# A change to a kernel

A Trainium2 kernel in Tile for eight cores. Each change is traced through the code before it is run; then its result is given, and at the end why.

## The inputs

From the reference program:

~~~python
D_MODEL = 1024
BATCH = 1
SEQ = 1024
DEPTH = 1
GRID_W = 64
CTX_LEN = 256
N_HEADS = 8
N_KV_HEADS = 2
HEAD_DIM = 128
Q_GROUP = N_HEADS // N_KV_HEADS
ATTN_WIDTH = N_HEADS * HEAD_DIM
KV_WIDTH = N_KV_HEADS * HEAD_DIM
ROPE_AXIS_DIM = HEAD_DIM // 2
ROPE_THETA = 10000.0
Q_BLOCK = 128
D_HYENA = D_MODEL // 2
HYENA_ORDER = 2
FILTER_EMB_DIM = 33
FILTER_HIDDEN = 64
FILTER_INNER = 2
DECAY_TARGET = 1e-2
FAST_DECAY_PCT = 0.3
SLOW_DECAY_PCT = 1.5
N_BRANCHES = 2
D_FF = 2816
CONV_W = 3
RMS_EPS = 1e-6
PROJ_WIDTH = ATTN_WIDTH + 2 * KV_WIDTH + (HYENA_ORDER + 1) * D_HYENA + N_BRANCHES * D_MODEL
N_MOD = 6
kernel_name = 'hybrid_gqa_hyena_convffn_prefix_dit'
_first_inputs = setup_float32
~~~

## The kernel

This version passes the check below. Parts that the changes do not touch are left out, as marked.

~~~python
import math
from contextlib import ExitStack
import numpy as np
import ml_dtypes
import concourse.bass as bass
from concourse import mybir
from concourse.kernels.custom_comms.operand import DstId, remote_transfer
from concourse.libnrt import PhysicalAddress, get_dma_mask_from_physical, logical_to_physical_core_id
from concourse.kernels.custom_comms.mesh import tile_mesh_allgather_device, tile_mesh_alltoall_device
AF = mybir.ActivationFunctionType
OP = mybir.AluOpType
AX = mybir.AxisListType
BF = mybir.dt.bfloat16
F32 = mybir.dt.float32
ET = mybir.EngineType
G8 = [list(range(8))]
MAGIC = 12582912.0
L = 1024
def input_shard_spec():
    m = ("core_a", "core_b", "hbm")
    return {"x": (None, m, None), "ctx": (None, m, None), "w_mod": (None, m, None), "c": (None, m), "c_ctx": (m,)}
def _consts():
# ... lines 23 to 39 left out
    slot = np.concatenate([idx, 1023 - idx])
# ... lines 41 to 47 left out
    cols = np.tile(np.arange(64), 16)
# ... lines 49 to 65 left out
def kernel(tc, ins, outs):
    nc = tc.nc
    V, S, T, P = nc.vector, nc.scalar, nc.tensor, nc.gpsimd
    K = {k: nc.inline_tensor(v, name="cst_" + k) for k, v in _consts().items()}
# ... lines 70 to 72 left out
    sb = es.enter_context(tc.sbuf_pool(name="sb", bufs=1))
    def tl(pool, shape, dt, name, tag=None, bufs=None):
        kw = {}
        if tag:
            kw["tag"] = tag
        if bufs:
            kw["bufs"] = bufs
        return pool.tile(shape, dt, name=name, **kw)
    ld = nc.sync.dma_start
    cnt = [0]
    def nxt_i():
        cnt[0] += 1
        return cnt[0]
# ... lines 86 to 88 left out
    def mmt(name, dt=F32, shape=None):
        return cur_ps[0].tile(shape or [128, 512], dt, name=name, tag="mm", bufs=cur_ps[1])
    es.enter_context(tc.manual_schedule(engines={ET.PE, ET.Activation, ET.DVE, ET.Pool, ET.SP}))
    es_mid = ExitStack()
    mid = es_mid.enter_context(tc.sbuf_pool(name="mid", bufs=1, side=None))
    def t4(name, shape=None):
        return mid.tile(shape or [128, 1024], F32, name=name, tag="t4", bufs=2)
    mhalf = sb.tile([128, 8], F32, name="mhalf")
    V.memset(mhalf[:], -0.5)
    warm = sb.tile([128, 1], F32, name="warm")
    crow = sb.tile([2, 128], BF, name="crow")
    ld(out=crow[0:1], in_=ins["c"][0:1, :])
    P.dma_start(out=crow[1:2], in_=ins["c_ctx"][:].unsqueeze(0))
    ident = sb.tile([128, 128], BF, name="ident")
    ald(out=ident[:], in_=K["ident"][:])
    wmod = mid.tile([128, 2048], BF, name="wmod", tag="F8")
    for j in range(4):
        (ald if j == 3 else ld)(out=wmod[:, 512 * j:512 * j + 512], in_=ins["w_mod"][0, :, 512 * j:512 * j + 512])
    prb = sb.tile([42, 128], BF, name="prb")
# ... lines 108 to 110 left out
    fw1b = mid.tile([64, 3, 64], BF, name="fw1b")
# ... lines 112 to 116 left out
    zT = mid.tile([33, 1024], F32, name="zT", tag="h8")
    P.dma_start(out=zT[:], in_=K["z"][:])
    S.activation(out=warm[:], in_=mhalf[:, 0:1], func=AF.Tanh)
    xb = sb.tile([128, 1024], BF, name="xb")
    ld(out=xb[:], in_=ins["x"][0])
    cxb = mid.tile([32, 1024], BF, name="cxb", tag="b2", bufs=4)
    ld(out=cxb[:], in_=ins["ctx"][0])
    prow = sb.tile([64, 128], BF, name="prow")
# ... lines 125 to 127 left out
    wkv = sb.tile([128, 8, 512], BF, name="wkv", tag="W10")
    for k in range(0, 8, 2):
        ld(out=wkv[:, k:k + 2], in_=ins["w_in"][0, 128 * k:128 * k + 256, 1024:1536].rearrange("(k p) c -> p k c", p=128))
    rope = mid.tile([128, 2, 128], F32, name="rope", tag="rope")
    ld(out=rope[:], in_=K["rope"][bass.ds(pid * 128, 128)])
    wn = mid.tile([128, 2, 128], BF, name="wn")
    ld(out=wn[:, 1], in_=ins["k_norm_w"][0:1].to_broadcast([128, 128]))
    ld(out=wn[:, 0], in_=ins["q_norm_w"][0:1].to_broadcast([128, 128]))
    brow = sb.tile([10, 512], BF, name="brow")
    ld(out=brow[0:10], in_=ins["b_in"][0].rearrange("(r c) -> r c", c=512))
    wq = sb.tile([128, 8, 1024], BF, name="wq", tag="B16")
# ... lines 139 to 145 left out
    whyt = mid.tile([128, 8, 192], BF, name="why", tag="why")
# ... lines 147 to 157 left out
    wout = mid.tile([64, 4, 64], BF, name="wout")
    ld(out=wout[:], in_=ins["filt_w_out"][0].rearrange("a (q c) -> a q c", q=4)[:, :, ch])
    dec = mid.tile([128, 8, 2, 64], BF, name="dec", tag="dec")
    ld(out=dec[:], in_=K["dec"][bass.ds(pid, 1)].rearrange("o p a b c -> (o p) a b c"))
    rot = mid.tile([128, 4, 2, 4], F32, name="rot")
    ld(out=rot[:], in_=K["rot"][:])
    skip = mid.tile([128, 2, 64], BF, name="skip")
    for o in range(2):
        ld(out=skip[:, o], in_=ins["hy_skip"][0, o:o + 1, ch].to_broadcast([128, 64]))
    dft = sb.tile([128, 2, 4, 512], BF, name="dft", tag="D0")
# ... lines 168 to 170 left out
    wmod2 = sb.tile([128, 4096], BF, name="wmod2", tag="D1")
# ... lines 172 to 174 left out
    for g in range(4):
        w = sb.tile([128, 8, 512], BF, name=f"wg{g}", tag=f"G{g}")
        for k in range(8):
            ld(out=w[:, k], in_=ins["w_in"][0, 128 * k:128 * k + 128, 3072 + 512 * g:3584 + 512 * g])
        wg.append(w)
    perm = sb.tile([128, 2, 128], BF, name="perm")
    ld(out=perm[:], in_=K["perm"][bass.ds(pid, 1)].rearrange("o p a b -> (o p) a b"))
    FC = 352
    fsl = bass.ds(pid * FC, FC)
    frow = sb.tile([10, FC], BF, name="frow")
    ld(out=frow[0:6], in_=ins["ffn_conv_w"][0].rearrange("j (a c) -> (j a) c", a=2)[:, fsl])
    ld(out=frow[6:8], in_=ins["ffn_conv_b"][0].rearrange("(a c) -> a c", a=2)[:, fsl])
    ld(out=frow[8:10], in_=ins["b_up"][0].rearrange("(a c) -> a c", a=2)[:, fsl])
    def bias_mm(dst, r, n, start, idt=ident, kr=10):
        T.matmul(dst, idt[0:kr, r:r + 1].to_broadcast([kr, n]), brow[0:kr, :], start=start, stop=not start)
    def rstd(dst, ss, n, inv):
        p = ss.shape[0]
        V.tensor_scalar(out=dst, in0=ss, scalar1=inv, scalar2=1e-6, op0=OP.mult, op1=OP.add)
        P.tensor_tensor(out=dst, in0=dst, in1=mhalf[0:p, 0:n], op=OP.pow)
    hp = []
    for g in range(2):
        hp.append(mid.tile([128, 1026], F32, name=f"hp{g}", tag=f"hp{g}"))
# ... lines 197 to 199 left out
    def warm_pe(n):
        for _ in range(n):
            T.matmul(junk_ps[:], ident[:], wmod[:, 0:512], start=True, stop=True)
    cps = mmt("cps", BF, [128, 1024])
    T.transpose(cps[:, 0:2], crow[:], ident[0:2, 0:2])
    cth = sb.tile([128, 4], F32, name="cth")
    S.activation(out=cth[:, 0:2], in_=cps[:, 0:2], func=AF.Tanh, scale=0.5)
    S.activation(out=warm[:], in_=mhalf[:, 0:1], func=AF.Sin)
    V.tensor_scalar(out=cth[:, 2:4], in0=cth[:, 0:2], scalar1=0.5, scalar2=0.5, op0=OP.mult, op1=OP.add)
    cT = sb.tile([128, 2], BF, name="cT")
    V.tensor_tensor(out=cT[:], in0=cps[:, 0:2], in1=cth[:, 2:4], op=OP.mult)
# ... lines 211 to 215 left out
    msb = sb.tile([128, 32], F32, name="msb")
    V.tensor_copy(out=msb[:], in_=mps[:, 0:32])
    fw1 = mid.tile([64, 3, 64], F32, name="fw1")
    hcol = sb.tile([128, 14], F32, name="hcol")
    fsc = mid.tile([64, 4], F32, name="fsc")
    def mlp_setup():
        V.tensor_copy(out=fw1[0:33, 0], in_=fw1b[0:33, 0])
        V.tensor_copy(out=fw1[:, 1:3], in_=fw1b[:, 1:3])
        php = mmt("php", BF, [128, 1024])
        T.transpose(php[:, 0:4], prh, ident[0:4, 0:4])
        V.tensor_copy(out=hcol[:, 0:4], in_=php[:, 0:4])
        V.tensor_scalar(out=fsc[:, 0:1], in0=hcol[0:64, 0:1], scalar1=1.0 / (2 * math.pi), scalar2=None, op0=OP.mult)
        V.tensor_tensor(out=fsc[:, 1:4], in0=hcol[0:64, 1:4], in1=fsc[:, 0:1].to_broadcast([64, 3]), op=OP.mult)
    hid = mid.tile([64, 1026], BF, name="hid")
    V.memset(hid[:, 513:514], 0.0)
    hid0 = mid.tile([64, 128], BF, name="hid0")
    V.memset(hid0[:], 0.0)
    mlp = {"x": zT}
    def mlp_mm(l):
        kk = 33 if l == 0 else 64
        cur = mlp["x"]
        mlp["ps"] = [mmt(f"fps{l}{n}") for n in range(2)]
        for n in range(2):
            T.matmul(mlp["ps"][n][0:64, :], fw1[0:kk, l], cur[0:kk, 512 * n:512 * n + 512], start=True, stop=True)
    def mlp_act(l):
        mlp["y"] = [mid.tile([64, 512], F32, name=f"fy{l}{n}", tag="fy", bufs=2) for n in range(2)]
        for n in range(2):
            S.activation(out=mlp["y"][n][:], in_=mlp["ps"][n][0:64, :], func=AF.Identity, scale=fsc[:, 0:1], bias=fsc[:, 1 + l:2 + l])
    def mlp_red(l, n):
        y = mlp["y"][n]
        y2 = mid.tile([64, 512], F32, name=f"fz{l}{n}", tag="fz", bufs=1)
        V.tensor_scalar(out=y2[:], in0=y[:], scalar1=MAGIC, scalar2=MAGIC, op0=OP.add, op1=OP.subtract)
        V.tensor_tensor(out=y[:], in0=y[:], in1=y2[:], op=OP.subtract)
    def mlp_sin(l, n):
        if n == 0:
            mlp["n"] = mid.tile([64, 1024], F32, name=f"fh{l}", tag=("F8", "h8")[l]) if l < 2 else None
        nxt = mlp["n"]
        dst = nxt[0:64, 512 * n:512 * n + 512] if l < 2 else hid[:, 514 * n:514 * n + 512]
        S.activation(out=dst, in_=mlp["y"][n][:], func=AF.Sin, scale=6.283185)
        if n:
            mlp["x"] = nxt
    mlp_setup()
    mall = sb.tile([128, 8, 32], F32, name="mall")
    st = sb.tile([128, 8], F32, name="st")
    xn = mid.tile([128, 1024], BF, name="xn", tag="b2", bufs=4)
    cxn = mid.tile([32, 1024], BF, name="cxn", tag="b2", bufs=4)
    col = sb.tile([128, 64], F32, name="col")
    with tc.collective(replica_groups=G8, shared_outs=[mall[:]], sems=1) as cc:
# ... lines 264 to 268 left out
        pcp = mmt("pcp", BF, [128, 1024])
        T.transpose(pcp[:, 0:64], prow[:], ident[0:64, 0:64])
        V.tensor_copy(out=col[:], in_=pcp[:, 0:64])
        V.tensor_scalar(out=xn[:], in0=xb[:], scalar1=st[:, 2:3], scalar2=None, op0=OP.mult)
        V.tensor_scalar(out=cxn[:], in0=cxb[:], scalar1=st[0:32, 3:4], scalar2=None, op0=OP.mult)
# ... lines 274 to 276 left out
        for k in range(8):
            T.transpose(xtp[k // 4][:, k % 4, :], xn[:, 128 * k:128 * k + 128], ident[:])
        for k in range(8):
            T.transpose(ctp[:, k, 0:32], cxn[:, 128 * k:128 * k + 128], ident[0:32, 0:32])
        mlp_mm(0)
        cc.wait_inc(cc.sems[0], 16, acquire=[mall[:]])
    hTx = [mid.tile([128, 4, 128], BF, name=f"hTx{i}") for i in range(2)]
    hTc = mid.tile([128, 8, 32], BF, name="hTc")
    mv = sb.tile([128, 2, 8, 2], F32, name="mv")
    mvf = mv[:].rearrange("p j k b -> p (j k) b")
    V.reduce_sum(out=mv[:].rearrange("p j k b -> p (j k b)"), in_=mall[:].rearrange("p r f -> p f r"), axis=AX.X)
    V.tensor_tensor(out=mvf, in0=mvf, in1=col[:, 16:32].unsqueeze(2).to_broadcast([128, 16, 2]), op=OP.add)
    A1 = sb.tile([128, 8, 2], F32, name="A1")
    V.scalar_tensor_tensor(out=A1[:], in0=mv[:, 1], scalar=1.0, in1=col[:, 0:8].unsqueeze(2).to_broadcast([128, 8, 2]), op0=OP.add, op1=OP.mult)
    for k in range(4):
        S.activation(out=hTx[1][:, k, :], in_=xtp[1][:, k, :], func=AF.Identity, scale=A1[:, 4 + k, 0:1], bias=mv[:, 0, 4 + k, 0:1])
        V.tensor_scalar(out=hTx[0][:, k, :], in0=xtp[0][:, k, :], scalar1=A1[:, k, 0:1], scalar2=mv[:, 0, k, 0:1], op0=OP.mult, op1=OP.add)
    htmp = mid.tile([128, 8, 32], F32, name="htmp", tag="fz", bufs=1)
    V.tensor_tensor(out=htmp[:], in0=ctp[:, :, 0:32], in1=A1[:, :, 1:2].to_broadcast([128, 8, 32]), op=OP.mult)
    V.tensor_tensor(out=hTc[:], in0=htmp[:], in1=mv[:, 0, :, 1:2].to_broadcast([128, 8, 32]), op=OP.add)
    hTall = [sb.tile([128, 8, 512], BF, name=f"hTall{i}", tag=f"A8{i}") for i in range(2)]
    hv = [hTall[k // 4][:].rearrange("p r (k t) -> p r k t", k=4)[:, :, k % 4] for k in range(8)]
    kva = sb.tile([128, 8, 640], BF, name="kva", tag="V10")
    kvown = mid.tile([128, 640], BF, name="kvown")
    TB = mid.tile([128, 2, 2, 128], F32, name="TB", tag="TB")
    def mk_tb(i, sc):
        V.scalar_tensor_tensor(out=TB[:, i, 0], in0=rope[:, 0], scalar=sc, in1=wn[:, i], op0=OP.mult, op1=OP.mult)
        rv = rope[:, 1].rearrange("p (a b) -> p a b", b=2)
        wv = wn[:, i].rearrange("p (a b) -> p a b", b=2)
        ov = TB[:, i, 1].rearrange("p (a b) -> p a b", b=2)
        for e in range(2):
            V.scalar_tensor_tensor(out=ov[:, :, e], in0=rv[:, :, e], scalar=sc, in1=wv[:, :, 1 - e], op0=OP.mult, op1=OP.mult)
    def rope_mul(src, nh, i, t):
        w = nh * 128
        t1, t2 = t[:, 0:w], t[:, 512:512 + w]
        V.tensor_tensor(out=t1.rearrange("p (h d) -> p h d", d=128), in0=src.rearrange("p (h d) -> p h d", d=128),
                        in1=TB[:, i, 0:1, :].to_broadcast([128, nh, 128]), op=OP.mult)
        s4 = src.rearrange("p (h a b) -> p h a b", h=nh, b=2)
        q4 = t2.rearrange("p (h a b) -> p h a b", h=nh, b=2)
        tb4 = TB[:, i, 1].rearrange("p (a b) -> p a b", b=2)
        for e in range(2):
            V.tensor_tensor(out=q4[:, :, :, e], in0=s4[:, :, :, 1 - e], in1=tb4[:, :, e].unsqueeze(1).to_broadcast([128, nh, 64]), op=OP.mult)
        return t1, t2
    def head_ss(src, dst, nh, p):
        for h in range(nh):
            junk = mid.tile([128, 128], BF, name=f"jk{nxt_i()}", tag="jk", bufs=1)
            S.activation(out=junk[0:p, :], in_=src[:, 128 * h:128 * h + 128], func=AF.Square, accum_out=dst[:, h:h + 1])
    qn = mid.tile([128, 1024], BF, name="qn", tag="b2", bufs=4)
    rq = mid.tile([128, 8], F32, name="rq")
    qss = mid.tile([128, 8], F32, name="qss")
    kss = mid.tile([128, 4], F32, name="kss")
    kcst = mid.tile([32, 4], F32, name="kcst")
    kn = mid.tile([128, 256], BF, name="kn")
    kcn = mid.tile([32, 512], BF, name="kcn")
    kcq = mid.tile([32, 256], F32, name="kcq", tag="X", bufs=1)
    with tc.collective(replica_groups=G8, shared_outs=[hTall[0][:], hTall[1][:], kva[:]], sems=2) as cc:
# ... lines 333 to 347 left out
        def q_mm(n):
            for k in range(8):
                T.matmul(qps[n][:], hTx[k // 4][:, k % 4, :], wq[:, k, 512 * n:512 * n + 512], start=(k == 0), stop=False)
            bias_mm(qps[n][:], n, 128, False, kr=10)
        tk = t4("tk")
        t1, t2 = rope_mul(kvps[:, 0:256], 2, 1, tk)
        head_ss(kvps[:, 0:256], kss[:, 0:2], 2, 128)
        S.activation(out=kvown[:, 256:512], in_=kvps[:, 256:512], func=AF.Copy)
        V.tensor_tensor(out=t1, in0=t1, in1=t2, op=OP.add)
# ... lines 357 to 361 left out
        V.tensor_tensor(out=kn[:].rearrange("p (h d) -> p h d", d=128), in0=t1.rearrange("p (h d) -> p h d", d=128),
                        in1=kss[:, 2:4].unsqueeze(2).to_broadcast([128, 2, 128]), op=OP.mult)
        rstd(kcst[:, 2:4], kcst[:, 0:2], 2, 1.0 / 128)
        V.tensor_tensor(out=kcq[:].rearrange("p (h d) -> p h d", d=128), in0=kvcps[0:32, 0:256].rearrange("p (h d) -> p h d", d=128),
                        in1=wn[0:32, 1:2, :].to_broadcast([32, 2, 128]), op=OP.mult)
        V.tensor_tensor(out=kcn[:, 0:256].rearrange("p (h d) -> p h d", d=128), in0=kcq[:].rearrange("p (h d) -> p h d", d=128),
                        in1=kcst[:, 2:4].unsqueeze(2).to_broadcast([32, 2, 128]), op=OP.mult)
        mlp_mm(1)
        ktp = mmt("ktp", BF, [128, 1024])
        for h in range(2):
            T.transpose(ktp[:, 128 * h:128 * h + 128], kn[:, 128 * h:128 * h + 128], ident[:])
        for h in range(4):
            T.transpose(ktp[:, 256 + 32 * h:288 + 32 * h], kcn[:, 128 * h:128 * h + 128], ident[0:32, 0:32])
        V.tensor_copy(out=kvown[:, 0:256], in_=ktp[:, 0:256])
        V.tensor_copy(out=kvown[:, 512:640], in_=ktp[:, 256:384])
# ... lines 377 to 381 left out
        mk_tb(0, 128.0 ** -0.5)
        qsb, tq = t4("qsb"), t4("tq")
        def q_copy(n):
            S.activation(out=qsb[:, 512 * n:512 * n + 512], in_=qps[n][:], func=AF.Copy)
        qpend = {}
        def q_post(n, part):
            sl = slice(512 * n, 512 * n + 512)
            if part == 0:
                qpend[n] = rope_mul(qsb[:, sl], 4, 0, tq)
            else:
                t1, t2 = qpend[n]
                V.tensor_tensor(out=qn[:, sl], in0=t1, in1=t2, op=OP.add)
        def q_rms(n):
            head_ss(qsb[:, 512 * n:512 * n + 512], qss[:, 4 * n:4 * n + 4], 4, 128)
            rstd(rq[:, 4 * n:4 * n + 4], qss[:, 4 * n:4 * n + 4], 4, 1.0 / 128)
        qT = mid.tile([128, 1024], BF, name="qT", tag="b2", bufs=4)
        def q_T(n):
            qtp = mmt(f"qtp{n}", BF, [128, 1024])
            for h in range(4 * n, 4 * n + 4):
                T.transpose(qtp[:, 128 * (h % 4):128 * (h % 4) + 128], qn[:, 128 * h:128 * h + 128], ident[:])
            S.activation(out=qT[:, 512 * n:512 * n + 512], in_=qtp[:, 0:512], func=AF.Copy)
        mlp_sin(1, 0)
# ... lines 404 to 406 left out
        q_mm(1)
        q_post(0, 0)
        q_post(0, 1)
        q_rms(0)
        mlp_act(2)
        q_copy(1)
        mlp_red(2, 0)
        mlp_red(2, 1)
        q_T(0)
        mlp_sin(2, 0)
        mlp_sin(2, 1)
# ... lines 418 to 420 left out
    kcT = mid.tile([128, 2, 2, 256], BF, name="kcT", tag="kcT")
    V.tensor_copy(out=kcT[:].rearrange("p a b (r t) -> p (a b) r t", r=8),
                  in_=kva[:, :, 512:640].rearrange("p r (q t) -> p q r t", q=4))
    q_post(1, 0)
    hs = mid.tile([128, 2, 8, 128], F32, name="hs", tag="h8")
    wv_ = wout[:].rearrange("a q c -> a (q c)")
    def cols(o, s):
        c0 = o + 256 * (s % 2) + (s % 4) // 2
        return slice(c0, c0 + 255, 2)
    pend = {}
    def taps(t2):
        aps = mmt(f"aps{t2}")
        for j in range(2):
            s = 2 * t2 + j
            T.matmul(aps[:, 256 * j:256 * j + 128], hid[:, cols(0 if s < 4 else 514, s)], wv_[:, 0:128], start=True, stop=(s != 0))
            if s == 0:
                T.matmul(aps[:, 0:128], hid0[:], wv_[:, 128:256], start=False, stop=True)
            T.matmul(aps[:, 256 * j + 128:256 * j + 256], hid[:, cols(1 if s < 4 else 513, s)], wv_[:, 128:256], start=True, stop=True)
        pend["taps", t2] = aps
    def taps_post(t2):
        aps = pend["taps", t2]
        ab = mid.tile([128, 2, 2, 2, 64], F32, name=f"ab{t2}", tag="fy", bufs=2)
        for j in range(2):
            V.tensor_tensor(out=ab[:, j], in0=aps[:, 256 * j:256 * j + 256].rearrange("p (d o c) -> p d o c", d=2, o=2),
                            in1=dec[:, 2 * t2 + j].unsqueeze(2).to_broadcast([128, 2, 2, 64]), op=OP.mult)
        a_ = ab[:, :, 0].rearrange("p j o c -> p j (o c)")
        b_ = ab[:, :, 1].rearrange("p j o c -> p j (o c)")
        P.tensor_tensor(out=hs[:, 0, 2 * t2:2 * t2 + 2], in0=a_, in1=b_, op=OP.add)
        V.tensor_tensor(out=hs[:, 1, 2 * t2:2 * t2 + 2], in0=a_, in1=b_, op=OP.subtract)
    skf = mid.tile([128, 128], F32, name="skf")
    fbx = {}
    def mk_fb():
        FB = fbx["FB"] = mid.tile([128, 4, 8, 128], BF, name="FB", tag="F8")
        P.tensor_tensor(out=FB[:, :, 0], in0=hs[:, 0, 0:4], in1=hs[:, 0, 4:8], op=OP.add)
        V.tensor_tensor(out=FB[:, :, 1], in0=hs[:, 1, 0:4], in1=hs[:, 1, 4:8], op=OP.add)
        V.tensor_tensor(out=FB[:, :, 2], in0=hs[:, 0, 0:4], in1=hs[:, 0, 4:8], op=OP.subtract)
        V.tensor_tensor(out=FB[:, :, 3], in0=hs[:, 1, 0:4], in1=hs[:, 1, 4:8], op=OP.subtract)
        V.tensor_scalar(out=skf[:], in0=skip[:].rearrange("p o c -> p (o c)"), scalar1=1.0 / (2 * L), scalar2=None, op0=OP.mult)
        V.tensor_scalar(out=FB[:, :, 4:8], in0=FB[:, :, 0:4], scalar1=-1.0, scalar2=None, op0=OP.mult)
    Kt = sb.tile([128, 2, 4, 2, 128], F32, name="Kt", tag="D1")
    def pair(ap, i, j):
        st_ = j - i
        stop = j + (1 if st_ > 0 else -1)
        return ap[:, i:(None if stop < 0 else stop):st_, :]
    LO = {(0, 0): (0, 1), (0, 1): (2, 7), (1, 0): (2, 3), (1, 1): (0, 5)}
    HI = {(0, 0): (2, 3), (0, 1): (4, 1), (1, 0): (0, 1), (1, 1): (6, 3)}
    def filt(ph):
# ... lines 468 to 478 left out
        for lh in range(2):
            m1 = mid.tile([128, 128], F32, name=f"m1_{ph}{lh}", tag="m1", bufs=4)
            S.activation(out=m1[:], in_=kps[:, 256 * lh:256 * lh + 128], func=AF.Copy, scale=rot[:, ph, lh, 2:3])
            m1s.append(m1)
        pend["filt", ph] = kps, m1s
    def filt_post(ph):
        kps, m1s = pend["filt", ph]
        m2s = []
        for lh in range(2):
            m2 = mid.tile([128, 128], F32, name=f"m2_{ph}{lh}", tag="m2", bufs=2)
            m2s.append(m2)
            V.scalar_tensor_tensor(out=m2[:], in0=kps[:, 256 * lh:256 * lh + 128], scalar=rot[:, ph, lh, 0:1], in1=skf[:], op0=OP.mult, op1=OP.add)
        for i, ms in ((0, m2s), (1, m1s)):
            for lh in range(2):
                V.scalar_tensor_tensor(out=Kt[:, i, ph, lh], in0=kps[:, 256 * lh + 128:256 * lh + 256], scalar=rot[:, ph, lh, 1 + 2 * i:2 + 2 * i], in1=ms[lh][:], op0=OP.mult, op1=OP.add)
    uT = mid.tile([128, 8, 192], BF, name="uT")
    hu, htm = {}, {}
    def stream_mm(g, h):
        o, n = ((0, 128), (128, 64))[g]
        if h == 0:
            hu[g] = hp[g]
        p = hu[g]
        hps = mmt(f"hps{g}{h}")
        for k in range(8):
            T.matmul(hps[0:n, :], whyt[:, k, o:o + n], hv[k][:, 4 * h:4 * h + 4], start=(k == 0), stop=(k == 7))
        pend["st", g, h] = hps
    def stream(g, h):
        stream_mm(g, h)
        stream_ev(g, h)
    def stream_ev(g, h):
        o, n = ((0, 128), (128, 64))[g]
        hps, p = pend["st", g, h], hu[g]
        S.activation(out=p[0:n, 1 + 512 * h:513 + 512 * h], in_=hps[0:n, :], func=AF.Identity, bias=hcol[0:n, 4 + g:5 + g])
        if h == 0:
            htm[g] = t4(f"hc{g}")
        P.tensor_scalar(out=htm[g][0:n, 512 * h:512 * h + 512], in0=p[0:n, 1 + 512 * h:513 + 512 * h], scalar1=hcol[0:n, 7 + 3 * g:8 + 3 * g],
                        scalar2=hcol[0:n, 12 + g:13 + g], op0=OP.mult, op1=OP.add)
    def stream_conv(g):
        n = (128, 64)[g]
        p = hu[g]
        w = [hcol[0:n, 6 + 3 * g + j:7 + 3 * g + j] for j in range(3)]
        tmp = htm[g]
        u = mid.tile([128, 1024], BF, name=f"hu{g}", tag="b2", bufs=4)
        V.scalar_tensor_tensor(out=tmp[0:n, :], in0=p[0:n, 0:1024], scalar=w[0], in1=tmp[0:n, :], op0=OP.mult, op1=OP.add)
        V.scalar_tensor_tensor(out=u[0:n, 0:512], in0=p[0:n, 2:514], scalar=w[2], in1=tmp[0:n, 0:512], op0=OP.mult, op1=OP.add)
        V.scalar_tensor_tensor(out=u[0:n, 1023:511:-1], in0=p[0:n, 514:1026], scalar=w[2], in1=tmp[0:n, 512:1024], op0=OP.mult, op1=OP.add)
        hu[g] = u
    def stream_T(g):
        o, n = ((0, 128), (128, 64))[g]
        u = hu[g]
        utp = mmt(f"utp{g}", BF, [128, 8, n])
        for s in range(8):
            T.transpose(utp[:, s, :], u[0:n, cols(0 if s < 4 else 512, s)], ident[0:n, 0:n])
        S.activation(out=uT[:, :, o:o + n], in_=utp[:], func=AF.Copy)
    hy = {}
    def mkX(o):
        z = uT[:, :, 128:192] if o == 0 else hy["zn"][:]
        X = mid.tile([128, 4, 4, 64], BF, name=f"X{o}", tag="X", bufs=1)
        V.tensor_tensor(out=X[:, :, 0], in0=z[:, 0:4], in1=z[:, 4:8], op=OP.add)
        V.tensor_tensor(out=X[:, :, 2], in0=z[:, 0:4], in1=z[:, 4:8], op=OP.subtract)
        V.tensor_scalar(out=X[:, 2:4, 1], in0=X[:, 2:4, 2], scalar1=-1.0, scalar2=None, op0=OP.mult)
        V.tensor_scalar(out=X[:, 2:4, 3], in0=X[:, 2:4, 0], scalar1=-1.0, scalar2=None, op0=OP.mult)
        hy["X"] = X
    def fwd(o):
        X = hy["X"]
        AB = [mmt(f"A{o}"), mmt(f"B{o}")]
# ... lines 545 to 555 left out
    def prod(o):
# ... lines 557 to 559 left out
        pr = mid.tile([128, 4, 4, 2, 64], F32, name=f"pr{o}", tag="h8")
        Y = mid.tile([128, 2, 4, 3, 64], BF, name=f"Y{o}", tag="Y", bufs=1)
        V.tensor_tensor(out=pr[:, 0], in0=a, in1=kc, op=OP.mult)
        V.tensor_tensor(out=pr[:, 1], in0=b, in1=ks, op=OP.mult)
        V.tensor_tensor(out=Y[:, 0, :, 1::-1, :], in0=pr[:, 0], in1=pr[:, 1], op=OP.add)
        V.tensor_tensor(out=pr[:, 2], in0=b, in1=kc, op=OP.mult)
        V.tensor_tensor(out=pr[:, 3], in0=a, in1=ks, op=OP.mult)
        V.tensor_tensor(out=Y[:, 1, :, 1::-1, :], in0=pr[:, 2], in1=pr[:, 3], op=OP.subtract)
        V.tensor_scalar(out=Y[:, :, :, 2], in0=Y[:, :, :, 0], scalar1=-1.0, scalar2=None, op0=OP.mult)
        hy["Y"] = Y
    def inv(o):
        Y = hy["Y"]
# ... lines 572 to 583 left out
        db = hy["db"] = mid.tile([128, 4, 64], F32, name=f"db{o}", tag="rope")
        S.activation(out=db[:], in_=yv[:, :, 1], func=AF.Copy)
        hy["y"] = yps[:].rearrange("p (t e c) -> p t e c", t=4, e=2)
    def gate(o):
        if o == 1:
            zs = hy["zs"] = mid.tile([128, 2, 8, 64], BF, name="zs", tag="TB")
        y = hy["y"]
        db = hy["db"]
        zn = mid.tile([128, 8, 64], F32, name=f"zn{o}", tag="dec")
        V.tensor_tensor(out=zn[:, 0:4], in0=y[:, :, 0], in1=db[:], op=OP.add)
        V.tensor_tensor(out=zn[:, 4:8], in0=y[:, :, 0], in1=db[:], op=OP.subtract)
# ... lines 595 to 598 left out
        else:
            for half in range(2):
# ... lines 601 to 603 left out
                for u in range(2):
                    d_ = ov[:, :, u] if half == 0 else ov[:, ::-1, u]
                    V.tensor_tensor(out=d_, in0=zv, in1=gv, op=OP.mult)
    gt = []
    def gatep(n):
        if not gt:
            gt.append(mid.tile([128, 2048], BF, name="gt"))
        gps = mmt(f"gps{n}")
        for k in range(8):
            T.matmul(gps[:], hTx[k // 4][:, k % 4, :], wg[n][:, k], start=(k == 0), stop=False)
        bias_mm(gps[:], 6 + n, 128, False)
        S.activation(out=gt[0][:, 512 * n:512 * n + 512], in_=gps[:], func=AF.Tanh, scale=0.5)
    oT = mid.tile([128, 8, 128], BF, name="oT")
    vctx = mid.tile([128, 2, 2, 128], BF, name="vctx")
    pes, PTs, ovs, osb, scs = {}, {}, {}, {}, {}
    def score(h):
        score_mm(h)
        score_post(h)
    def score_mm(h):
        g = h // 4
        sc = cur_ps[0].tile([128, 1536], F32, name=f"sc{h}", tag="sc", bufs=1)
        lq = qT[:, 128 * h:128 * h + 128]
        for n in range(2):
            T.matmul(sc[:, 512 * n:512 * n + 512], lq, kva[:, 4 * n:4 * n + 4, 128 * g:128 * g + 128], start=True, stop=True)
        T.matmul(sc[:, 1024:1280], lq, kcT[:, 0, g, :], start=True, stop=True)
        scs[h] = sc
    def score_post(h):
        sc = scs[h]
        mx = mid.tile([128, 4], F32, name=f"mx{h}", tag="mx", bufs=3)
        V.reduce_max(out=mx[:, 0:1], in_=sc[:, 0:1280], axis=AX.X)
        V.tensor_scalar(out=mx[:, 1:2], in0=mx[:, 0:1], scalar1=rq[:, h:h + 1], scalar2=-1.0, op0=OP.mult, op1=OP.mult)
        pe = mid.tile([128, 1280], BF, name=f"pe{h}", tag="pe", bufs=2)
        S.activation(out=pe[:], in_=sc[:, 0:1280], func=AF.Exp, scale=rq[:, h:h + 1], bias=mx[:, 1:2], accum_out=mx[:, 2:3])
        pes[h] = pe, mx
        if h:
            recip(h - 1)
    def recip(h):
        mx = pes[h][1]
        V.reciprocal(out=mx[:, 3:4], in_=mx[:, 2:3])
    def ptrans(h):
        if h == 0:
            PTs["b"] = sb.tile([128, 2, 10, 128], BF, name="PT", tag="W10")
        PT = PTs[h] = PTs["b"][:, h % 2]
        for half in range(2):
            ptp = cur_ps[0].tile([128, 1024], BF, name=f"ptp{h}{half}", tag="ptp", bufs=2)
            for i in range(5):
                c = 5 * half + i
                T.transpose(ptp[:, 128 * i:128 * i + 128], pes[h][0][:, 128 * c:128 * c + 128], ident[:])
            S.activation(out=PT[:, 5 * half:5 * half + 5, :].rearrange("p a b -> p (a b)"), in_=ptp[:, 0:640], func=AF.Copy)
        ovs[h] = ptp[:, 768:1024].bitcast(F32)
    def pv(h):
        g, j = h // 4, h % 4
        mx = pes[h][1]
        for kt in range(10):
            rv = kva[:, kt, 256 + 128 * g:384 + 128 * g] if kt < 8 else vctx[:, g, kt - 8, :]
            T.matmul(ovs[h], PTs[h][:, kt, :], rv, start=(kt == 0), stop=(kt == 9))
        ob = osb[h] = mid.tile([128, 128], BF, name=f"osb{h}", tag="osb", bufs=4)
        S.activation(out=ob[:], in_=ovs[h], func=AF.Copy, scale=mx[:, 3:4])
    def o_T(h0, h1):
        otp = mmt(f"otp{h0}", BF, [128, 1024])
        for h in range(h0, h1):
            T.transpose(otp[:, 128 * (h - h0):128 * (h - h0) + 128], osb[h][:], ident[:])
        S.activation(out=oT[:, h0:h1].rearrange("p a b -> p (a b)"), in_=otp[:, 0:128 * (h1 - h0)], func=AF.Copy)
    def mod2_mm():
        mps2 = mmt("mps2")
        for j in range(32):
            T.matmul(mps2[:, j:j + 1], wmod2[:, 128 * j:128 * j + 128], cT[:, 0:1], start=True, stop=True)
        S.activation(out=msb2[:], in_=mps2[:, 0:32], func=AF.Copy)
    msb2 = sb.tile([128, 32], F32, name="msb2")
    mall2 = sb.tile([128, 8, 32], F32, name="mall2")
    mv2 = sb.tile([128, 4, 8], F32, name="mv2")
    A2 = sb.tile([128, 8], F32, name="A2")
    fcol = sb.tile([128, 3, 10], F32, name="fcol")
    V.memset(fcol[:], 0.0)
    fcb = sb.tile([128, 3, 2], F32, name="fcb")
    feb = sb.tile([128, 3, 2, 2], F32, name="feb")
    wao = [sb.tile([128, 4, 1024], BF, name=f"wao{i}", tag=f"A8{i}") for i in range(2)]
    woo = sb.tile([128, 8, 1024], BF, name="woo", tag="B16")
    fnw = sb.tile([128, 1024], BF, name="fnw")
    def ld_w1():
        for k in range(8):
            for n in range(2):
                ld(out=woo[:, k, 512 * n:512 * n + 512], in_=ins["w_o"][0, 128 * k:128 * k + 128, 512 * n:512 * n + 512])
        ld(out=bob[:], in_=ins["b_o"][0:1].to_broadcast([128, 1024]))
        ld(out=fnw[:], in_=ins["final_norm_w"][:].unsqueeze(0).to_broadcast([128, 1024]))
    def ld_w2():
        for k in range(8):
            for n in range(2):
                ld(out=wao[k // 4][:, k % 4, 512 * n:512 * n + 512], in_=ins["w_attn_out"][0, 128 * k:128 * k + 128, 512 * n:512 * n + 512])
    def ffn_cols():
        fp_ = mmt("fp_", BF, [128, 3, 10])
        for j in range(3):
            m = (128, 128, 96)[j]
            T.transpose(fp_[0:m, j], frow[:, 128 * j:128 * j + m], ident[0:10, 0:10])
        V.tensor_copy(out=fcol[:, 0:2], in_=fp_[:, 0:2])
        V.tensor_copy(out=fcol[0:96, 2], in_=fp_[0:96, 2])
        V.tensor_tensor(out=fcb[:], in0=fcol[:, :, 0:2], in1=fcol[:, :, 2:4], op=OP.add)
# ... lines 701 to 707 left out
    def mk_hb():
        for i, j in enumerate((0, 3)):
            hb_ = mid.tile([128, 2, 8], BF, name=f"ghb{i}")
            V.tensor_copy(out=hb_[:, 0], in_=mv2[:, j])
            V.tensor_tensor(out=hb_[:, 1], in0=mv2[:, j], in1=hb_[:, 0], op=OP.subtract)
            hbs.append(hb_)
    bob = mid.tile([128, 1024], BF, name="bob", tag="hp1")
    xl = mid.tile([128, 1024], BF, name="xl", tag="hp0")
    def mk_grow(i, fac):
        if not grw:
            grw.append(mid.tile([128, 2, 1024], F32, name="grw", tag="F8"))
        hb_ = hbs[i]
        for n in range(2):
            gp = mmt(f"gp{i}{n}")
            for q in range(4):
                for e in range(2):
                    T.matmul(gp[:, 128 * q:128 * q + 128], hb_[:, e, 4 * n + q:4 * n + q + 1].to_broadcast([128, 128]), ident[:],
                             start=(e == 0), stop=(e == 1))
            S.activation(out=grw[0][:, i, 512 * n:512 * n + 512], in_=gp[:], func=AF.Copy, scale=fac)
    def mul_wo(ks):
        for k in ks:
            P.tensor_tensor(out=woo[:, k], in0=woo[:, k], in1=grw[0][:, 0], op=OP.mult)
    def fold_x():
        t_ = t4("xpb")
        P.tensor_tensor(out=t_[:], in0=bob[:], in1=grw[0][:, 0], op=OP.mult)
        P.tensor_tensor(out=t_[:], in0=t_[:], in1=t_[:], op=OP.add)
        P.tensor_tensor(out=t_[:], in0=t_[:], in1=xb[:], op=OP.add)
        P.tensor_copy(out=xb[:], in_=t_[:])
        P.tensor_tensor(out=xl[:], in0=t_[:], in1=xb[:], op=OP.subtract)
    def fold_dn():
        for j in range(3):
            m = (128, 128, 96)[j]
            P.tensor_tensor(out=wdn[0:m, j], in0=wdn[0:m, j], in1=grw[0][0:m, 1], op=OP.mult)
        P.tensor_tensor(out=grw[0][:, 1], in0=grw[0][:, 1], in1=bob2[0][:], op=OP.mult)
    bob2 = []
    def ld_bd():
        bob2.append(mid.tile([128, 1024], BF, name="bdb", tag="hp1"))
        ld(out=bob2[0][:], in_=ins["b_down"][0:1].to_broadcast([128, 1024]))
    def mod2_ag():
        tile_mesh_allgather_device(tc, mall2[:], msb2[:], "R p f -> S p R f", replica_groups=G8)
    def mod2_post():
        V.reduce_sum(out=mv2[:].rearrange("p j k -> p (j k)"), in_=mall2[:].rearrange("p r f -> p f r"), axis=AX.X)
        V.tensor_tensor(out=mv2[:].rearrange("p j k -> p (j k)"), in0=mv2[:].rearrange("p j k -> p (j k)"), in1=col[:, 32:64], op=OP.add)
        V.scalar_tensor_tensor(out=A2[:], in0=mv2[:, 2], scalar=1.0, in1=col[:, 8:16], op0=OP.add, op1=OP.mult)
    wup = [sb.tile([128, 8, FC], BF, name=f"wup{a}", tag=f"G{a}") for a in range(2)]
    wdn = sb.tile([128, 3, 1024], BF, name="wdn", tag="G2")
    def ld_ffn():
        for a in range(2):
            for k in range(0, 8, 2):
                ld(out=wup[a][:, k:k + 2], in_=ins["w_up"][0, 128 * k:128 * k + 256, bass.ds(pid * FC + 2816 * a, FC)].rearrange("(k p) c -> p k c", p=128))
        for j in range(3):
            m = (128, 128, 96)[j]
            ld(out=wdn[0:m, j], in_=ins["w_down"][0, bass.ds(pid * FC + 128 * j, m)])
    hya = []
    def a2a_send():
        hya.append(mid.tile([128, 2, 8, 64], BF, name="hya", tag="why"))
        with tc.collective(replica_groups=G8, shared_outs=[hya[0][:]], sems=1) as cc:
            for par in range(2):
                cc.remote_dma_broadcast_einops(hya[0][:, par], hy["zs"][:, par], remote_sem=cc.sems[0], rearrange="R P S F -> S P R F")
            cc.wait_inc(cc.sems[0], 32, acquire=[hya[0][:]])
    who = []
    def ld_who():
        who.append(sb.tile([128, 4, 1024], BF, name="who", tag="G3"))
        for k in range(4):
            for n in range(2):
                ld(out=who[0][:, k, 512 * n:512 * n + 512], in_=ins["w_hy_out"][0, 128 * k:128 * k + 128, 512 * n:512 * n + 512])
# ... lines 774 to 777 left out
    def hyena_cols():
        plp = mmt("plp", BF, [128, 1024])
        T.transpose(plp[:, 0:10], prl, ident[32:42, 32:42])
        S.activation(out=hcol[:, 4:14], in_=plp[:, 0:10], func=AF.Copy)
    def hid_fix():
        V.tensor_copy(out=hid[:, 512:513], in_=hid[:, 1025:1026])
        V.tensor_copy(out=hid0[:, 0:1], in_=hid[:, 0:1])
# ... lines 785 to 787 left out
    for h in range(2):
        for t in range(2):
            T.transpose(vcp[:, (2 * h + t) * 128:(2 * h + t) * 128 + 128], kcT[:, 1, h, 128 * t:128 * t + 128], ident[:])
    S.activation(out=vctx[:].rearrange("p a b c -> p (a b c)"), in_=vcp[:, 0:512], func=AF.Copy)
    hyena_cols()
    stream_mm(1, 0)
    score_post(0)
    taps(0)
    taps(1)
    taps_post(0)
    taps_post(1)
    q_rms(1)
    def seq(*fs_):
        for f in fs_:
            if isinstance(f, tuple):
                f[0](*f[1:])
            else:
                f()
    aop = []
    def aop_mm(h0, h1):
        if h0 == 0:
            aop.extend(mmt(f"aop{n}") for n in range(2))
        for n in range(2):
            for h in range(h0, h1):
                T.matmul(aop[n][:], oT[:, h], wao[h // 4][:, h % 4, 512 * n:512 * n + 512], start=(h == 0), stop=(h == 7))
    hyx, mixh = {}, []
    def hyp_mm():
        hyx["ps"] = hyp = cur_ps[0].tile([128, 1536], F32, name="hyp", tag="sc", bufs=1)
        for q in range(4):
            for par in range(2):
                T.matmul(hyp[:, 128 * q:128 * q + 128], hya[0][:, par, 2 * q:2 * q + 2].rearrange("p a b -> p (a b)"), perm[:, par], start=(par == 0), stop=(par == 1))
        hyT = hyx["T"] = mid.tile([128, 4, 128], BF, name="hyT", tag="rope")
        V.tensor_copy(out=hyT[:].rearrange("p a b -> p (a b)"), in_=hyp[:, 0:512])
    def hop_mm(n):
        if n == 0:
            mixh.append(t4("mixh"))
        hop = hyx["ps"][:, 512 + 512 * n:1024 + 512 * n]
        for q in range(4):
            T.matmul(hop, hyx["T"][:, q], who[0][:, q, 512 * n:512 * n + 512], start=(q == 0), stop=(q == 3))
        V.scalar_tensor_tensor(out=mixh[0][:, 512 * n:512 * n + 512], in0=gt[0][:, 1024 + 512 * n:1536 + 512 * n], scalar=1.0, in1=hop, op0=OP.add, op1=OP.mult)
    SLOT = [
        [[(stream_ev, 1, 0), (stream, 1, 1)], [(taps, 2), (taps, 3), (taps_post, 2), (taps_post, 3), (q_post, 1, 1), mk_fb, (stream, 0, 0)]],
        [[mod2_mm, mod2_ag, (q_T, 1), (stream_conv, 1)], [(filt, 0), (filt, 1), (filt_post, 0)]],
        [[(stream, 0, 1), (filt_post, 1)], [(filt, 2), (stream_T, 1), (filt, 3), (mkX, 0), (filt_post, 2)]],
        [[(fwd, 0), (filt_post, 3), mod2_post, mk_hb, (prod, 0)], [(gatep, 0), (gatep, 1), ld_w2]],
        [[(mk_grow, 0, 0.5), (stream_conv, 0), (gatep, 2), fold_x, (mul_wo, range(8))], [(inv, 0), (stream_T, 0), (gate, 0), (mkX, 1), (o_T, 0, 4)]],
        [[(fwd, 1), (prod, 1)], [(gatep, 3), ld_who, ld_ffn, ld_bd, (mk_grow, 1, 1.0)]],
        [[(inv, 1), (gate, 1), a2a_send], [(aop_mm, 0, 4), ffn_cols]],
        [[(o_T, 4, 7), (aop_mm, 4, 7)], [hyp_mm, (hop_mm, 0), fold_dn, (hop_mm, 1)]],
    ]
    for h in range(8):
        if h < 7:
            score_mm(h + 1)
        ptrans(h)
        if h < 7:
            score_post(h + 1)
        else:
            recip(7)
        seq(*SLOT[h][0])
        pv(h)
        seq(*SLOT[h][1])
    o_T(7, 8)
    aop_mm(7, 8)
    mixb = mid.tile([128, 1024], BF, name="mixb", tag="b2", bufs=4)
    mix = t4("mix")
    for n in range(2):
        sl = slice(512 * n, 512 * n + 512)
        V.scalar_tensor_tensor(out=mix[:, sl], in0=gt[0][:, sl], scalar=1.0, in1=aop[n][:], op0=OP.add, op1=OP.mult)
        V.tensor_tensor(out=mixb[:, sl], in0=mix[:, sl], in1=mixh[0][:, sl], op=OP.add)
    es_ps.close()
    es_ps = ExitStack()
    cur_ps[0], cur_ps[1] = es_ps.enter_context(tc.psum_pool(name="psC", bufs=1, reuse_waits="tile")), 8
    wop = [mmt(f"wop{n}") for n in range(2)]
    for n in range(2):
        sl = slice(512 * n, 512 * n + 512)
        T.matmul(wop[n][:], ident[:], xb[:, sl], start=True, stop=False)
        T.matmul(wop[n][:], ident[:], xl[:, sl], start=False, stop=False)
    mixT = mid.tile([128, 1024], BF, name="mixT", tag="b2", bufs=4)
    for n in range(2):
        mtp = mmt(f"mtp{n}", BF, [128, 1024])
        for k in range(4 * n, 4 * n + 4):
            T.transpose(mtp[:, 128 * (k % 4):128 * (k % 4) + 128], mixb[:, 128 * k:128 * k + 128], ident[:])
        S.activation(out=mixT[:, 512 * n:512 * n + 512], in_=mtp[:, 0:512], func=AF.Copy)
    x2 = mid.tile([128, 1024], BF, name="x2", tag="b2", bufs=4)
    sqj = mid.tile([128, 512], BF, name="sqj", tag="X")
    for n in range(2):
        for k in range(4):
            T.matmul(wop[n][:], mixT[:, 128 * k:128 * k + 128], woo[:, k, 512 * n:512 * n + 512], start=False, stop=False)
    for n in range(2):
        sl = slice(512 * n, 512 * n + 512)
        for k in range(4, 8):
            T.matmul(wop[n][:], mixT[:, 128 * k:128 * k + 128], woo[:, k, sl], start=False, stop=(k == 7))
        S.activation(out=sqj[:], in_=wop[n][:], func=AF.Square, accum_out=st[:, 4 + n:5 + n])
        if n == 0:
            V.tensor_scalar(out=st[:, 6:7], in0=st[:, 4:5], scalar1=1.0 / 1024, scalar2=1e-6, op0=OP.mult, op1=OP.add)
        else:
            V.tensor_scalar(out=st[:, 7:8], in0=st[:, 5:6], scalar1=1.0 / 1024, scalar2=st[:, 6:7], op0=OP.mult, op1=OP.add)
            P.tensor_tensor(out=st[:, 7:8], in0=st[:, 7:8], in1=mhalf[:, 0:1], op=OP.pow)
        V.tensor_copy(out=x2[:, sl], in_=wop[n][:])
    dg = mid.tile([128, 128], BF, name="dg", tag="jk", bufs=1)
    V.tensor_scalar(out=dg[:], in0=ident[:], scalar1=st[:, 7:8], scalar2=None, op0=OP.mult)
    h2 = [sb.tile([128, 2, 128], BF, name=f"h2{i}") for i in range(4)]
    h2a = [sb.tile([128, 2, 8, 256], BF, name=f"h2a{i}", tag=f"D{i}") for i in range(2)]
    h2all = [h2a[i // 2][:, i % 2] for i in range(4)]
    xnew = sb.tile([128, 1024], F32, name="xnew")
    with tc.collective(replica_groups=G8, shared_outs=h2all, sems=4) as cc:
# ... lines 894 to 904 left out
        for n in range(2):
            sl = slice(512 * n, 512 * n + 512)
            V.tensor_tensor(out=xnew[:, sl], in0=wop[n][:], in1=grw[0][:, 1, sl], op=OP.add)
        for i in range(4):
            cc.wait_inc(cc.sems[i], 16, acquire=[h2all[i]])
# ... lines 910 to 914 left out
    def pst(name):
        return ps2.tile([128, 512], F32, name=name, tag="up", bufs=8)
    MS = (128, 128, 96)
    acts = {}
    def up(j):
        m = MS[j]
        pss = [[pst(f"ups{j}{a}{h}") for h in range(2)] for a in range(2)]
        if j:
            order = [(a, k, h) for h in range(2) for a in range(2) for k in range(8)]
        else:
            order = [(a, k, h) for k0 in (0, 2) for a in range(2) for k in (k0, k0 + 1) for h in range(2)]
            order += [(a, k, h) for h in range(2) for a in range(2) for k in range(4, 8)]
        for a, k, h in order:
            T.matmul(pss[a][h][0:m, :], wup[a][:, k, 128 * j:128 * j + m], h2v[k][:, 4 * h:4 * h + 4], start=(k == 0), stop=(k == 7))
        return pss
    def conv(j, pss):
        m = MS[j]
        us = fs.tile([128, 2, 1024], F32, name=f"fu{j}", tag="fu", bufs=2)
        sv = fs.tile([128, 2], F32, name=f"sv{j}")
        act = acts[j] = fs.tile([128, 1024], BF, name=f"act{j}")
        w = [[fcol[0:m, j, 2 * i + a:2 * i + a + 1] for a in range(2)] for i in range(3)]
        def tap(a, i, dst, src):
            V.scalar_tensor_tensor(out=us[0:m, a, dst], in0=src, scalar=w[i][a], in1=us[0:m, a, dst], op0=OP.mult, op1=OP.add)
# ... lines 938 to 960 left out
    PC = ((0, 512), (512, 256), (768, 256))
    PC = ((0, 512), (512, 256), (768, 256))
    def down(n, i, js=(0, 1, 2)):
        c0, w = PC[n]
        g = 512 // w
        if js[0] == 0:
            dns[n, i] = pst(f"dn{n}{i}")[:].rearrange("p (g w) -> p g w", w=w)
        for e in range(g):
            t = g * i + e
            for j in js:
                T.matmul(dns[n, i][:, e], acts[j][0:MS[j], 128 * t:128 * t + 128], wdn[0:MS[j], j, c0:c0 + w], start=(j == 0), stop=(j == 2))
    for j in range(3):
        conv(j, up(j))
    snd = [fs.tile([128, 8, w], BF, name=f"snd{n}") for n, (c0, w) in enumerate(PC)]
    rcv = [fs.tile([128, 8, w], BF, name=f"rcv{n}") for n, (c0, w) in enumerate(PC)]
    def evac(n, i):
        g = 512 // PC[n][1]
        if i % 2:
            S.activation(out=snd[n][:, g * i:g * i + g], in_=dns[n, i], func=AF.Copy)
        else:
            V.tensor_copy(out=snd[n][:, g * i:g * i + g], in_=dns[n, i])
    xh2 = fs.tile([128, 1024], BF, name="xh2")
    xl2 = fs.tile([128, 1024], BF, name="xl2")
    P.tensor_copy(out=xh2[:], in_=xnew[:])
    P.tensor_tensor(out=xl2[:], in0=xnew[:], in1=xh2[:], op=OP.subtract)
    oall = sb.tile([128, 8, 1024], BF, name="oall", tag="B16")
    P.memset(oall[:], 0.0)
    yps = []
    def gather(n):
        c0, w = PC[n]
        yps.append(pst(f"yps{n}"))
        d = yps[n][:, 0:w]
        for i, t_ in enumerate((xh2, xl2)):
            T.matmul(d, ident[:], t_[:, c0:c0 + w], start=(i == 0), stop=False)
        for r in range(8):
            T.matmul(d, ident[:], rcv[n][:, r], start=False, stop=(r == 7))
    yb = fs.tile([128, 1024], BF, name="yb")
    z = fs.tile([128, 1024], F32, name="z")
    s2 = fs.tile([128, 8], F32, name="s2")
    with tc.collective(replica_groups=G8, shared_outs=[t_[:] for t_ in rcv], sems=3) as cc:
        def send(n):
            cc.remote_dma_broadcast_einops(rcv[n][:], snd[n][:], remote_sem=cc.sems[n], rearrange="R P S F -> S P R F")
# ... lines 1003 to 1033 left out
    with tc.collective(replica_groups=G8, shared_outs=[oall[:]], sems=1) as cc:
        for arm in tc.SwitchCoreId([ET.Pool], n=256):
            node = arm.node_id_4
            rank = arm.logical % 8
            ps = int(arm) % 128
            phys = [logical_to_physical_core_id(arm.logical - rank + r, node, trn_type="TRN2") for r in range(8)]
            masks = [get_dma_mask_from_physical(p, phys[0]) for p in phys]
            assert phys[rank] == ps and all(p // 8 == ps // 8 for p in phys)
            pa = PhysicalAddress.from_phys(phys[0])
            cc.remote_dma_fused([remote_transfer(dst_ids=[DstId(rid=pa.rid, pnc=pa.pnc)], dma_engine_mask=masks[rank],
# ... lines 1044 to 1051 left out
~~~

## The check

Each version is built for the chip and then run in the instruction-level simulator with its race detector on. The run must end, and the outputs must be finite and agree with the reference within bounds. A version can fail by a data race, a semaphore race, a deadlock, NaN or inf, wrong values, a read of memory that it has not written, or a refusal by the build. The simulator fills memory that was never written with NaN and refuses most reads of bytes that still belong to an earlier tile. Tile gives a tile its slot at its first write; tiles of one tag take their slots in the order in which the code first writes them, while other ready work may be reordered; a deadlock over slots is found when the kernel is built. The race detector takes semaphore waits and drains, with what follows from them, as order. Queue order serves between TensorE's matmuls and transposes, except in the row-tile case below; on another engine it does not order a compute instruction's write after an earlier compute instruction's read, whatever the distance. It also counts as data races, when nothing orders them, two engines on one PSUM bank and 32-partition quadrant, reads included; two matmuls from different row tiles of one tiling mode into one bank and quadrant; and two Pool instructions in which different Q7 cores both read or both write the same 16 partitions, the cores being counted from each operand's start partition. A wait on an engine's compute instruction covers its earlier compute instructions. Most reads of SBUF or PSUM bytes last written under another tensor's name are refused, padding included.

## Change 1, to the kernel above

~~~diff
--- before.py
+++ after.py
@@ -820,25 +820,30 @@
         V.tensor_copy(out=hyT[:].rearrange("p a b -> p (a b)"), in_=hyp[:, 0:512])
     def hop_mm(n):
         if n == 0:
-            mixh.append(t4("mixh"))
+            mixh.append(mid.tile([128, 1024], BF, name="mixh", tag="kcT"))
         hop = hyx["ps"][:, 512 + 512 * n:1024 + 512 * n]
         for q in range(4):
             T.matmul(hop, hyx["T"][:, q], who[0][:, q, 512 * n:512 * n + 512], start=(q == 0), stop=(q == 3))
-        V.scalar_tensor_tensor(out=mixh[0][:, 512 * n:512 * n + 512], in0=gt[0][:, 1024 + 512 * n:1536 + 512 * n], scalar=1.0, in1=hop, op0=OP.add, op1=OP.mult)
+    def hop_post():
+        for n in range(2):
+            V.scalar_tensor_tensor(out=mixh[0][:, 512 * n:512 * n + 512], in0=gt[0][:, 1024 + 512 * n:1536 + 512 * n], scalar=1.0,
+                                   in1=hyx["ps"][:, 512 + 512 * n:1024 + 512 * n], op0=OP.add, op1=OP.mult)
     SLOT = [
-        [[(stream_ev, 1, 0), (stream, 1, 1)], [(taps, 2), (taps, 3), (taps_post, 2), (taps_post, 3), (q_post, 1, 1), mk_fb, (stream, 0, 0)]],
-        [[mod2_mm, mod2_ag, (q_T, 1), (stream_conv, 1)], [(filt, 0), (filt, 1), (filt_post, 0)]],
-        [[(stream, 0, 1), (filt_post, 1)], [(filt, 2), (stream_T, 1), (filt, 3), (mkX, 0), (filt_post, 2)]],
-        [[(fwd, 0), (filt_post, 3), mod2_post, mk_hb, (prod, 0)], [(gatep, 0), (gatep, 1), ld_w2]],
-        [[(mk_grow, 0, 0.5), (stream_conv, 0), (gatep, 2), fold_x, (mul_wo, range(8))], [(inv, 0), (stream_T, 0), (gate, 0), (mkX, 1), (o_T, 0, 4)]],
+        [[(stream, 1, 1)], [(taps, 2), (taps, 3), (taps_post, 2), (taps_post, 3), (q_post, 1, 1), (stream, 0, 0), mod2_mm, mod2_ag]],
+        [[mk_fb, (q_T, 1), (stream, 0, 1)], [(filt, 0), (stream_conv, 1), (filt, 1)]],
+        [[(filt_post, 0), (filt_post, 1), (filt, 2)], [(filt, 3), (filt_post, 2), (stream_T, 1), (mkX, 0), (filt_post, 3)]],
+        [[(fwd, 0), (prod, 0)], [(gatep, 0), (gatep, 1), ld_w2, (stream_conv, 0), mod2_post, mk_hb]],
+        [[(inv, 0), (o_T, 0, 4), (stream_T, 0), (gate, 0), (mkX, 1)], [(gatep, 2), (mk_grow, 0, 0.5), fold_x, (mul_wo, range(8))]],
         [[(fwd, 1), (prod, 1)], [(gatep, 3), ld_who, ld_ffn, ld_bd, (mk_grow, 1, 1.0)]],
-        [[(inv, 1), (gate, 1), a2a_send], [(aop_mm, 0, 4), ffn_cols]],
-        [[(o_T, 4, 7), (aop_mm, 4, 7)], [hyp_mm, (hop_mm, 0), fold_dn, (hop_mm, 1)]],
+        [[(inv, 1), (gate, 1), a2a_send], [(aop_mm, 0, 4), (o_T, 4, 7), ffn_cols]],
+        [[(aop_mm, 4, 7)], [hyp_mm, fold_dn, (hop_mm, 0), (hop_mm, 1), hop_post]],
     ]
     for h in range(8):
         if h < 7:
             score_mm(h + 1)
         ptrans(h)
+        if h == 0:
+            stream_ev(1, 0)
         if h < 7:
             score_post(h + 1)
         else:
@@ -849,11 +854,9 @@
     o_T(7, 8)
     aop_mm(7, 8)
     mixb = mid.tile([128, 1024], BF, name="mixb", tag="b2", bufs=4)
-    mix = t4("mix")
     for n in range(2):
         sl = slice(512 * n, 512 * n + 512)
-        V.scalar_tensor_tensor(out=mix[:, sl], in0=gt[0][:, sl], scalar=1.0, in1=aop[n][:], op0=OP.add, op1=OP.mult)
-        V.tensor_tensor(out=mixb[:, sl], in0=mix[:, sl], in1=mixh[0][:, sl], op=OP.add)
+        V.scalar_tensor_tensor(out=mixb[:, sl], in0=gt[0][:, sl], scalar=1.0, in1=aop[n][:], op0=OP.add, op1=OP.mult)
     es_ps.close()
     es_ps = ExitStack()
     cur_ps[0], cur_ps[1] = es_ps.enter_context(tc.psum_pool(name="psC", bufs=1, reuse_waits="tile")), 8
@@ -864,9 +867,10 @@
         T.matmul(wop[n][:], ident[:], xl[:, sl], start=False, stop=False)
     mixT = mid.tile([128, 1024], BF, name="mixT", tag="b2", bufs=4)
     for n in range(2):
-        mtp = mmt(f"mtp{n}", BF, [128, 1024])
+        mtp = mmt(f"mtp{n}")
         for k in range(4 * n, 4 * n + 4):
-            T.transpose(mtp[:, 128 * (k % 4):128 * (k % 4) + 128], mixb[:, 128 * k:128 * k + 128], ident[:])
+            for i, m_ in enumerate((mixh[0], mixb)):
+                T.matmul(mtp[:, 128 * (k % 4):128 * (k % 4) + 128], m_[:, 128 * k:128 * k + 128], ident[:], start=(i == 0), stop=(i == 1))
         S.activation(out=mixT[:, 512 * n:512 * n + 512], in_=mtp[:, 0:512], func=AF.Copy)
     x2 = mid.tile([128, 1024], BF, name="x2", tag="b2", bufs=4)
     sqj = mid.tile([128, 512], BF, name="sqj", tag="X")
~~~

### Trace

1. Hunks in order.
 - `mixh` leaves tag t4 and becomes a BF [128,1024] tile of `mid` under tag "kcT".
 - `hop_mm` loses its Vector op. `hop_post` evacuates banks 1 and 2 of `hyp` (PSUM tag sc) after both halves.
 - SLOT is reordered: mod2, mk_fb, filt, stream_conv, stream_T, mk_grow, fold_x, o_T and gatep(2) move.
 - `stream_ev(1, 0)` moves between `ptrans(0)` and `score_post(1)`.
 - `mix` (t4) is gone, and `mixb` (tag b2) holds only the attention half.
 - `mtp` becomes F32 [128,512], filled by two identity matmuls per block instead of one transpose.

2. Does tag kcT fit `mixh`, and is it free? `kcT` is [128,2,2,256] BF, 2048 bytes; `mixh` is 1024 × 2 = 2048 bytes. The readers of `kcT` are the vcp transposes and `T.matmul(sc[:, 1024:1280], lq, kcT[:, 0, g, :]...)`, the last in `score_mm(7)` at h=6. The first write of `mixh` is `hop_post` in SLOT[7][1]. The release waits for earlier PE instructions only, and no `kcT` reader follows.

3. `hop_post`. The PE order is hyp_mm (bank 0 of the three), then hop n=0 into columns 512:1024 and n=1 into 1024:1536, one bank each. Vector copies bank 0 to `hyT`, which the hop matmuls need, so that read precedes them. `hop_post` reads banks 1 and 2 only after the matmuls that wrote them. Each Vector op has one PSUM input (`hyx["ps"]`); `gt` is in SBUF. `fold_dn` runs on Pool with `wdn` and `grw`, all SBUF. No engine pair shares a bank here unordered.

4. Tag t4, two slots. First writes run tk, tq and qsb, then hc1, hc0, xpb. `hc1` is first written by Pool in `stream_ev(1, 0)`. The last uses of qsb are `q_post(1,0)` and `q_rms(1)`, both before the loop. `hc0` comes in `stream(0,0)`, listed after `q_post(1,1)`, the last read of tq. `xpb` comes in SLOT[4][1]; `stream_conv(1)` is in [1][1] and `stream_conv(0)` in [3][1]. With mixh and mix gone, nothing follows. No write waits on a later read.

5. `hu[g]` is rebound by `stream_conv`. stream(1,1) in [0][0] precedes stream_conv(1) in [1][1]. stream(0,0) in [0][1] and stream(0,1) in [1][0] precede stream_conv(0) in [3][1]. stream_T(1) in [2][1] and stream_T(0) in [4][0] follow their convs. `bob` (hp1) and `xl` (hp0) reuse slots whose last readers are these convs; fold_x comes later.

6. Tag b2, four slots: cxb, xn, cxn, qn, then qT, hu1, hu0, mixb, mixT, x2. The new order still writes hu1 ([1][1]) before hu0 ([3][1]), then mixb. mixb takes the slot of qn, last read by `q_T(1)` in [1][0]. By the first write of mixT, hu1, hu0 and qT have had their last reads too, that of qT in score_mm(7). No write waits on a later read.

7. PSUM tag mm: its count is set in left-out lines. sc takes three banks and ptp two, so three remain for mm. Slots by hand:
 - Start: hps10 is read by Activation before hps11 is needed. aps2 and aps3 are followed by their posts, then hps00 and mps2 are each evacuated by Activation.
 - Middle: kps0 and kps1 are live together. filt_post(0) and filt_post(1) precede filt(2). Then kps2 and kps3 are live, filt_post(2) follows, and utp1 has a third slot. fwd(0) takes two, and prod(0) follows directly.
 - [4][0]: yps lives until gate(0); otp0 and utp0 are freed by Activation copies that do not need gate. inv's matmuls are left out.
 - End: aop0 and aop1 stay live. otp4, fp_ and otp7 share the third, each evacuated before the next.

 No tile waits on something behind it on the same queue.

8. m1 has four buffers: filt(0) and filt(1) make four, and filt_post(0) and (1) consume them before filt(2). Again four for filt(2) and filt(3). m2 has two buffers, and filt_post(0) and (1) are now adjacent on Vector: does m2_10 overwrite m2_00 unordered? Tile's release for m2_00 depends on all its accessors, the `Kt` ops included, so the write waits on them. Adjacency alters no dependence.

9. mod2 now precedes mk_fb. wmod2 and Kt share D1, 8192 bytes each; mod2_mm in [0][1] reads wmod2 before the first Kt write in [2][0]. On Pool, `mod2_ag` now stands before the FB add. Could Vector in mk_fb wait on Pool, Pool on peers, and peers on this core? As data the send needs `msb2`, from PE and Activation work listed earlier, on every core alike. The printed lines give no path back to mk_fb.

10. FB and grw share F8: filt(3) in [2][1] is FB's last reader, mk_grow(0) in [4][1] the first writer of grw. hs and pr share h8: mk_fb in [1][0] against prod(0) in [3][0]. Both orders hold. mv2 is written in [3][1] and mk_hb follows at once; mk_grow needs `hbs` only in [4][1]. The Kt slices for all four ph are written by filt_post(3) in [2][1], before prod(0).

11. o_T. `o_T(0, 4)` in [4][0] reads osb 0 to 3, written by pv(0) to pv(3), and now stands before pv(4) writes osb4 into the slot of osb0. `(o_T, 4, 7)` in [6][1] follows pv(6). `aop_mm(4, 7)` reads `oT[:, 4:7]` after it. osb7 is transposed by o_T(7,8). All eight heads are covered once.

12. Weights. wao reuses hTall, last read by stream(0,1) in [1][0], while ld_w2 is in [3][1]. G2 is freed by gatep(2) in [4][1] before ld_ffn in [5][1]. bdb replaces bob after fold_x. hya replaces whyt after stream(0,1).

13. The two-matmul transpose. `T.matmul(mtp[...], m_[:, block], ident[:], start=(i == 0), stop=(i == 1))` gives block.T @ I, so the sum is mixh.T + mixb.T. Does the next block's start harm the previous one? The Trainium skill's PSUM page says first_mm clears the written bits of the whole bank but not the data; each 128-column group is complete before the next start, so nothing reopened is lost. 512 F32 columns fill exactly one bank. Both operands are BF16, accumulation is F32, and Activation casts to mixT.

14. Values. Before: one BF16 rounding of an F32 sum. Now: each half is rounded, then the sum is rounded at mixT. That is an error of the order of one BF16 ulp per element, comparable with the rounding of every other BF16 operand here. psC reuses banks of aop and hyp; the Vector reads of both are recorded accesses, which the releases wait for.

15. Weighing: no step leaves a fault. The riskiest accesses are mixh in kcT's slot, closed by score_mm(7) at h=6, and the interleaved groups in mtp, closed by finishing each block's pair before the next start. The residue is inv, filt and the mm count, which are left out. The forecast is a pass.

Verdict before the run: it passes the check (chance of passing: 86 in 100).

### Result

The version passed the check.

## Why change 1 passed

A near version deadlocked:

~~~text
concourse.bass_interp.DeadlockException: Deadlock detected!
Tile who_1369 (needed by I-1370, InstDMACopy from kernel.py::773) is waiting for a slot of tag 'G3' of pool 'sb' (bufs=1); all of that tag's slots are held by wg3_235.
Tile osb4_1225 (needed by I-1226, InstActivation from kernel.py::661) is waiting for a slot of tag 'osb' of pool 'mid' (bufs=4); all of that tag's slots are held by osb0_700, osb1_833, osb2_952, osb3_1083.
Tile otp0_1273 (needed by I-1274, InstMatmult from kernel.py::665) is waiting for a slot of tag 'mm' of pool 'psB' (bufs=3); all of that tag's slots are held by gp00_1239, gp01_1249, gps2_1227.
[cut]
~~~

From that version to this one:

~~~diff
--- before.py
+++ after.py
@@ -834,5 +834,5 @@
         [[(filt_post, 0), (filt_post, 1), (filt, 2)], [(filt, 3), (filt_post, 2), (stream_T, 1), (mkX, 0), (filt_post, 3)]],
         [[(fwd, 0), (prod, 0)], [(gatep, 0), (gatep, 1), ld_w2, (stream_conv, 0), mod2_post, mk_hb]],
-        [[(inv, 0), (stream_T, 0), (gate, 0), (mkX, 1)], [(gatep, 2), (mk_grow, 0, 0.5), fold_x, (mul_wo, range(8)), (o_T, 0, 4)]],
+        [[(inv, 0), (o_T, 0, 4), (stream_T, 0), (gate, 0), (mkX, 1)], [(gatep, 2), (mk_grow, 0, 0.5), fold_x, (mul_wo, range(8))]],
         [[(fwd, 1), (prod, 1)], [(gatep, 3), ld_who, ld_ffn, ld_bd, (mk_grow, 1, 1.0)]],
         [[(inv, 1), (gate, 1), a2a_send], [(aop_mm, 0, 4), (o_T, 4, 7), ffn_cols]],
@@ -869,6 +869,6 @@
     for n in range(2):
         mtp = mmt(f"mtp{n}")
-        for i, m_ in enumerate((mixh[0], mixb)):
-            for k in range(4 * n, 4 * n + 4):
+        for k in range(4 * n, 4 * n + 4):
+            for i, m_ in enumerate((mixh[0], mixb)):
                 T.matmul(mtp[:, 128 * (k % 4):128 * (k % 4) + 128], m_[:, 128 * k:128 * k + 128], ident[:], start=(i == 0), stop=(i == 1))
         S.activation(out=mixT[:, 512 * n:512 * n + 512], in_=mtp[:, 0:512], func=AF.Copy)
~~~

The easiest place to break is `osb`, which has four buffers. `pv(4)` writes osb4 by an Activation copy into osb0's slot, so `o_T(0, 4)` must read osb0 first. This version lists `(o_T, 0, 4)` in SLOT[4][0], ahead of `pv(4)`.

The near version listed it after `(gatep, 2), (mk_grow, 0, 0.5)`, and its message shows the cycle. osb4 waits while osb0 to osb3 hold the slots. otp0, which would release osb0, waits because gp00, gp01 and gps2 hold all three `mm` slots. Those three are emptied by Activation instructions (a Tanh for gps2, copies for gp00 and gp01) written after the osb4 copy. who waits on wg3, whose reader `gatep(3)` lies behind. The deciding rule, tile slots plus in-order queues, comes from the message and the code.

The kernel before the change also had `o_T` after `pv(4)`. Likely protection: gps2, gp00 and gp01 were evacuated before `pv(4)`, and only yps, utp0 and otp0 came after, which fit three slots (`inv` is partly left out).

The second hunk matters for values. With `i` outside, each later block's start clears the bank's bits (the Trainium skill's PSUM page), so on a chip three of four blocks would lose the `mixh` half: not run. The passing order finishes each pair first.

On a chip. No chip run of this version is shown, and a pass in the simulator leaves that open.

The trace in hindsight. The forecast was right. Step 11 decided it, with step 7's slot count and step 13 for the values. Step 2 is false in "waits for earlier PE instructions only": `V.tensor_copy(out=kcT[:]...` also accesses kcT, and a release depends on all accessors. Step 4 is false in "First writes run tk, tq and qsb": `rope_mul(qsb[:, sl], 4, 0, tq)` reads qsb, so qsb is written before tq. Neither alters the outcome. Step 7's inferred three `mm` slots are confirmed by "bufs=3" in the message. Steps 7 and 10 rested partly on the left-out `inv` and `filt`; the pass settles those for the simulator.

To carry over. When a reader of a rotating tile moves past the write that reuses its slot, check whether that reader's PSUM slot can be freed without the engine that is waiting. When matmul pairs share a bank, check that each pair ends before the next start.
